# A change to a kernel

A Trainium2 kernel in raw Bass. Each change is traced through the code before it is run; then its result is given, and at the end why.

## The inputs

From the reference program:

~~~python
D_MODEL = 1024
BATCH = 1
SEQ = 256
DEPTH = 1
DEC_BATCH = 1
DEC_SEQ = 64
PAST_LEN = 128
CHUNK = 64
QBLOCK = 128
GLA_HEADS = 4
GLA_DK = D_MODEL // 8
GLA_DV = D_MODEL // 4
GLA_LOW_RANK = 16
GLA_TAU = 16.0
SB_HEADS = 16
SB_DH = D_MODEL // SB_HEADS
N_GROUPS = 4
EXPERTS_PER_GROUP = 8
N_EXPERTS = N_GROUPS * EXPERTS_PER_GROUP
TOP_K_IN_GROUP = 2
EXPERT_FF = D_MODEL // 2
DEEPNORM_ALPHA = (2.0 * DEPTH) ** 0.25
DEEPNORM_BETA = (8.0 * DEPTH) ** -0.25
LN_EPS = 1e-5
GLA_QK = GLA_HEADS * GLA_DK
GLA_V = GLA_HEADS * GLA_DV
SB_W = SB_HEADS * SB_DH
IN_SPLITS = (GLA_QK, GLA_QK, GLA_V, GLA_V, GLA_LOW_RANK, SB_W, SB_W, SB_W, D_MODEL, D_MODEL)
IN_WIDTH = sum(IN_SPLITS)
IN_OFFSETS = tuple(int(o) for o in np.cumsum(IN_SPLITS)[:-1])
kernel_name = "streaming_gla_stickbreak_hmoe"
~~~

The reference program's inputs, by name, type and shape:

~~~text
x_prompt: float32 [1, 256, 1024]
x_sample: float32 [1, 64, 1024]
cache_sb_k: float32 [1, 1, 128, 16, 64]
cache_sb_v: float32 [1, 1, 128, 16, 64]
state_gla: float32 [1, 1, 4, 128, 256]
c_prompt: float32 [1, 1024]
c_sample: float32 [1, 1024]
w_cond: float32 [1, 1024, 6144]
b_cond: float32 [1, 6144]
w_in: float32 [1, 1024, 8208]
w_gla_a2: float32 [1, 16, 512]
b_gla_a: float32 [1, 512]
gla_norm_g: float32 [1, 4, 256]
w_branch_a: float32 [1, 1024, 1024]
w_branch_b: float32 [1, 1024, 1024]
w_out: float32 [1, 1024, 1024]
ln1_g: float32 [1, 1024]
ln1_b: float32 [1, 1024]
w_group: float32 [1, 1024, 4]
b_group: float32 [1, 4]
w_router: float32 [1, 1024, 32]
b_router: float32 [1, 32]
w_exp_gate: float32 [1, 32, 1024, 512]
w_exp_up: float32 [1, 32, 1024, 512]
w_exp_down: float32 [1, 32, 512, 1024]
ln2_g: float32 [1, 1024]
ln2_b: float32 [1, 1024]
~~~

## The kernel

This version passes the check below. Parts that the changes do not touch are left out, as marked.

~~~python
from contextlib import ExitStack
import concourse.bass as bass
from concourse import mybir
F32 = mybir.dt.float32
F32R = mybir.dt.float32r
BF16 = mybir.dt.bfloat16
I32 = mybir.dt.int32
ALU = mybir.AluOpType
ACT = mybir.ActivationFunctionType
AXX = mybir.AxisListType.X
P = 128
D = 1024
KT = D // P
SEQ, DSEQ, PAST = 256, 64, 128
T = SEQ + DSEQ
TR = (128, 128, 64)
TC = (slice(0, 128), slice(128, 256), slice(256, 320))
GH, DK, DV = 4, 128, 256
# ... lines 19 to 21 left out
E = NG * EPG
FF = 512
FT = FF // P
EPS = 1e-5
ALPHA = 2.0 ** 0.25
# ... lines 27 to 33 left out
CB = 512
CW = KT * CB
DENSE_RING = 2
HI_SLOT, COND_SLOT = 2, 3
# ... lines 38 to 45 stand in the diff
    groups, chunks, turns = [], [], []
    def chunk(matrix, col, slot=None):
        if slot is None:
            slot = sum(c[2] < DENSE_RING for c in chunks) % DENSE_RING
        chunks.append((matrix, col, slot))
    def cond(c, slot=None):
# ... lines 52 to 58 left out
    def project(name, i, matrix, first, engine="act"):
# ... lines 60 to 70 left out
    for name, first, n in (("qa", 0, 4), ("ka", 512, 4), ("va", 1024, 8)):
# ... lines 72 to 74 left out
    for name, first in (("qb", 3088), ("kb", 4112), ("vb", 5136)):
# ... lines 76 to 79 left out
    for name, first in (("ga", 2048), ("gta", 6160), ("gtb", 7184)):
        for i in range(KT):
            project(name, i, "in", first)
            if n % 3 == 1:
# ... lines 84 to 97 stand in the diff
    return sum(g[2] == engine for g in GROUPS[:upto + 1])
def build(nc, a, out):
    ctx = ExitStack()
    with ctx:
        def sb(name, shape, dt=F32, stack=ctx):
            return stack.enter_context(nc.sbuf_tensor(name, shape, dt))
        def sem(name):
            return ctx.enter_context(nc.semaphore(name))
        ident = sb("ident", [P, P])
        ones = sb("ones", [P, P])
# ... lines 108 to 124 left out
        mod = sb("mod", [P, 6 * KT, 2])
        total = sb("total", [P, GH])
        eps_col = sb("eps_col", [P, 1])
        stats = sb("stats", [P, 12, 12])
        mv = sb("mv", [P, 12, 2])
# ... lines 130 to 134 left out
        w_lo = [sb(f"w_lo{i}", [P, KT, CB], F32R, s0_) for i in range(DENSE_RING)]
        w_hi = sb("w_hi", [P, KT, CB], F32R, s0_)
        s0_.close()
        ring = [sb(f"ring{i}", [P, CW]) for i in range(DENSE_RING + 1)]
# ... lines 139 to 148 left out
        s0 = sb("s0", [P, GH, DV], F32, s1)
        s1_ = ExitStack()
        w_lra_hi = sb("w_lra_hi", [P, KT, RANK], F32R, s1_)
# ... lines 152 to 157 stand in the diff
        h_lo1 = sb("h_lo1", [P, KT, T], F32R, s1_)
        s1_.close()
        obT = sb("obT", [P, KT, T], F32, s1)
# ... lines 161 to 166 left out
        s1_ = ExitStack()
# ... lines 168 to 171 left out
        s1_ = ExitStack()
# ... lines 173 to 190 left out
        m_hi = sb("m_hi", [P, KT, T], F32R, s2_)
        m_lo = sb("m_lo", [P, KT, T], F32R, s2_)
# ... lines 193 to 202 left out
        ones_r = sb("ones_r", [P, P], F32R, s2_)
        s2_.close()
        oa_lo = sb("oa_lo", [P, KT, T], F32R, s2)
# ... lines 206 to 214 stand in the diff
        hf = sb("hf", [P, 3, D])
        x2n = hf
        gf_rows = sb("gf_rows", [P, 2, D])
# ... lines 218 to 239 left out
        s4 = ExitStack()
        ln1 = sb("ln1", [P, 2, D], F32, s4)
        s4.close()
        xrow = [sb(f"xrow{i}", [P, CB]) for i in range(3)]
        xg = hf[:, 1, 0:CB].rearrange("p (q c s) -> p q c s", q=4, c=2)
        gs = hf[:, 0, 0:FF]
# ... lines 246 to 251 stand in the diff
        ybuf = nc.dram_tensor("expert_rows", [4 * T, CB], F32, kind="Internal").ap()
        hbuf = nc.dram_tensor("expert_inputs", [2 * T, CB], F32, kind="Internal").ap()
        bank = [ctx.enter_context(nc.psum_tensor(f"bank{i}", [P, 512], F32)) for i in range(8)]
        names = """const_ready rows_in x_in lra_in misc_in vecs_in x1_in cols_t silu_ready mod_ready xn_ready xn_t xt_ready
            h_dve h_act h_pool hi_ready lo_ready lra_hi lra_lo h_moved ob_hi_ready ob_lo_ready cond_in
# ... lines 257 to 263 stand in the diff
            scattered1 scattered2 index_ps weighted summed_pool gated_pool comb_in0 comb_in1 comb_in2 vcol_ready
            pcol_ready fin_ready stored act_chain dve_chain pool_chain gla_stored rstd_ready nrm_sum pe_passed
            pool_passed""".split()
        S = {n: sem(n) for n in names}
# ... lines 268 to 271 left out
            def add(self, ins):
                self.n += 1
                return ins.then_inc(self.s, 1)
            def done(self):
                self.eng.wait_ge(self.s, self.n)
        def consumed(i):
            return S["proj_ready"], max(n for n, g in enumerate(GROUPS) if g[3] == i) + 1
        USED = ("gu_ps", "gu_ps", "down_ps")
        def arrived(i):
            slot = DENSE[i][2]
            return (S["cond_in"] if slot == COND_SLOT else chunk_in[slot]), 16 * sum(c[2] == slot for c in DENSE[:i + 1])
# ... lines 283 to 293 stand in the diff
            def expert_chunk(e, q, slot):
                s = chunk_in[slot]
                dst = ring[slot]
                if q < 2:
                    w = (a["w_exp_gate"], a["w_exp_up"])[q][0]
                    src = w[bass.ds(e, 1)].rearrange("e (p k) n -> p (e k n)", k=KT)
                    sp.dma_start(dst[:, :], src).then_inc(s, 16)
                else:
                    src = a["w_exp_down"][0][bass.ds(e, 1)].rearrange("e (p f) n -> p (e f n)", f=FT)
                    sp.dma_start(dst[:, :], src).then_inc(s, 16)
            sp.dma_start(rows[0:8, :], a["c_prompt"].rearrange("a (k p) -> (a k) p", p=P)).then_inc(S["rows_in"], 16)
            sp.dma_start(rows[8:16, :], a["c_sample"].rearrange("a (k p) -> (a k) p", p=P)).then_inc(S["rows_in"], 16)
            sp.dma_start(rows[16:64, :], a["b_cond"].rearrange("a (k p) -> (a k) p", p=P)).then_inc(S["rows_in"], 16)
# ... lines 307 to 312 stand in the diff
            for i in sorted(range(ND), key=freed):
                name, c0, slot = DENSE[i]
                before = [n for n in range(i) if DENSE[n][2] == slot]
                if before:
                    sp.wait_ge(*consumed(before[-1]))
# ... lines 318 to 341 stand in the diff
                        sp.wait_ge(S[USED[q]], it * 3 + (r + 1))
                        expert_chunk(it * 3 + (3 + r), q, base(r) + q)
            for e in (30, 31):
                for q in range(3):
                    sp.wait_ge(S[USED[q]], e - 2)
                    expert_chunk(e, q, base(e) + q)
            sp.wait_ge(S["plan_ready"], 1)
            n_over = sp.value_load(plan_i[0:1, 2 * OVER:2 * OVER + 1], min_val=0, max_val=OVER)
            with sp.If(n_over > 0):
                with sp.Fori(0, n_over) as i:
                    e = sp.value_load(plan_i[0:1, bass.ds(i, 1)], min_val=0, max_val=E - 1)
                    for q in range(3):
                        sp.wait_ge(S[USED[q]], i + E)
# ... lines 355 to 359 left out
        def _(pool):
# ... lines 361 to 413 left out
            for j in range(ROUNDS):
                ch.done()
                lo, hi = E * j, E * j + E
# ... lines 417 to 423 left out
            def rest(upto):
                while rests[0] < min(upto, len(PROJECTIONS)):
                    n = rests[0]
                    slot, c = DENSE[GROUPS[PROJECTIONS[n]][3]][2], slice((n % 4) * P, (n % 4 + 1) * P)
                    raw = ring[slot][:, :].rearrange("p (k n) -> p k n", k=KT)
                    pool.wait_ge(S["hi_ready"], n + 1)
                    pool.tensor_tensor(w_lo[slot][:, :, c], raw[:, :, c], w_hi[:, :, c].bitcast(F32), ALU.subtract)\
                        .then_inc(S["lo_ready"], 1)
                    rests[0] += 1
# ... lines 433 to 455 left out
            pool.dma_start(x1[:, 0:2, :], a["x_prompt"][0].rearrange("(t p) d -> p t d", p=P)).then_inc(S["x1_in"], 16)
            pool.dma_start(x1[0:64, 2, :], a["x_sample"][0]).then_inc(S["x1_in"], 16)
            rest(PROJECTIONS.index(group_index("ba", 0)) + 3)
            pool.dma_start(w_route[:, :, 0:NG], a["w_group"][0].rearrange("(k p) n -> p k n", p=P)).then_inc(S["x1_in"], 16)
            pool.dma_start(w_route[:, :, NG:NG + E], a["w_router"][0].rearrange("(k p) n -> p k n", p=P)).then_inc(S["x1_in"], 16)
# ... lines 461 to 470 stand in the diff
                    pool.wait_ge(S["xg_t"], n - 2)
                if not isinstance(n, int):
                    pool.sem_inc(S["pool_passed"], 1)
# ... lines 474 to 483 left out
            pool.wait_ge(S["norm_ready"], 3)
# ... lines 485 to 492 left out
            with pool.Fori(0, (E - 3) // 6) as it:
                for r in range(1, 7):
                    gather(it * 6 + (r + 2), (r + 2) % 6, (r + 2) % 3, True)
                    scatter(it * 6 + r, r % 6, r % 3)
# ... lines 497 to 502 stand in the diff
            pool.dma_start(ln2[:, 1, :], a["ln2_b"][0].partition_broadcast(P)).then_inc(S["vecs_in"], 16)
            scatter(E - 1, (E - 1) % 6, (E - 1) % 3)
            pool.wait_ge(S["plan_ready"], 1)
            n_over = pool.value_load(plan_i[0:1, 2 * OVER:2 * OVER + 1], min_val=0, max_val=OVER)
            with pool.If(n_over > 0):
                with pool.Fori(0, n_over) as i:
# ... lines 509 to 526 left out
            pool.tensor_tensor(y1, y1, gf_rows[:, 0, :], ALU.mult).then_inc(S["gated_pool"], 1)
        @block.scalar
        def _(act):
# ... lines 530 to 540 left out
            def take(name, i):
                n = g[0]
                assert GROUPS[n][:2] == (name, i)
                src = bank[n % PROJ_BANKS]
                act.wait_ge(S["proj_ready"], n + 1)
# ... lines 546 to 562 left out
                elif name in ("vat", "vbt"):
                    dst = va if name == "vat" else vb
                    X.activation(dst[:, 0:2, i * P:i * P + P], src[:, 0:2 * P].rearrange("p (t d) -> p t d", t=2), ACT.Copy)
                    ins = X.activation(dst[0:64, 2, i * P:i * P + P], src[0:64, 2 * P:3 * P], ACT.Copy)
                else:
                    dst = {"ga": ga, "gta": gta, "gtb": gtb}[name]
# ... lines 569 to 579 left out
            act.wait_ge(S["nrm_sum"], 1)
# ... lines 581 to 588 left out
            def modulate(k):
                for g_, c in ((0, slice(0, SEQ)), (1, slice(SEQ, T))):
                    ch.add(X.activation(htmp[k][:, c], htmp[k][:, c], ACT.Identity, bias=mod[:, k, g_:g_ + 1],
                                        scale=mod[:, KT + k, g_:g_ + 1]))
# ... lines 593 to 603 left out
            def high(n):
                if n >= len(PROJECTIONS):
                    return
                i = GROUPS[PROJECTIONS[n]][3]
                c = slice((n % 4) * P, (n % 4 + 1) * P)
                act.wait_ge(*arrived(i))
                if n >= 4:
                    act.wait_ge(S["proj_ready"], PROJECTIONS[n - 4] + 1)
                raw = ring[DENSE[i][2]][:, :].rearrange("p (k n) -> p k n", k=KT)
                X.activation(w_hi[:, :, c], raw[:, :, c], ACT.Copy).then_inc(S["hi_ready"], 1)
# ... lines 614 to 653 left out
            act.wait_ge(S["taken_act"], taken_count(group_index("vbt", 7), "act"))
# ... lines 655 to 664 left out
            act.wait_ge(S["nrm_sum"], 2)
            deviation(0, 12)
            def soft(h):
# ... lines 668 to 675 left out
                X.activation(b[:, :], b[:, :], ACT.Ln, bias=1.0).then_inc(S["l_ready"], 1)
# ... lines 677 to 695 left out
            first = PROJECTIONS.index(g[0])
            act.wait_ge(S["proj_ready"], g[0])
            for j in range(KT):
                act.wait_ge(S["o_taken"], j + 1)
                X.activation(ob_hi[:, j, :], obT[:, j, :], ACT.Copy).then_inc(S["ob_hi_ready"], 1)
            high(first + 3)
            act.wait_ge(S["taken_act"], g[0])
            X.activation(gtb[:, :, :], gtb[:, :, :], ACT.Sigmoid).then_inc(S["sig_ready"], 1)
            X.activation(ga[:, :, :], ga[:, :, :], ACT.Silu).then_inc(S["sig_ready"], 1)
            high(first + 4)
            X.activation(gta[:, :, :], gta[:, :, :], ACT.Sigmoid).then_inc(S["sig_ready"], 1)
            for j in range(KT):
                if j >= 2:
                    high(first + 3 + j)
                act.wait_ge(S["oa_ready"], j + 1)
                X.activation(oa_hi[:, j, :], ga[:, j, :], ACT.Copy).then_inc(S["oa_hi_ready"], 1)
# ... lines 712 to 753 stand in the diff
            act.wait_ge(S["ex_in"], 2)
            X.activation(r1[:, 5, :], r1[:, 4, :], ACT.Exp).then_inc(S["ex_out"], 1)
# ... lines 756 to 758 left out
            def rows_out(n, b, before):
                act.wait_ge(S["down_ps"], n + 1)
                if before is not None:
                    act.wait_ge(S[f"scattered{b}"], before * 16)
                X.activation(ystage[b][:, :], bank[3][:, :], ACT.Copy).then_inc(S["ys_ready"], 1)
            def step(n, b, before):
                silu(n)
                rows_out(n, b, before)
# ... lines 767 to 777 stand in the diff
            n_over = act.value_load(plan_i[0:1, 2 * OVER:2 * OVER + 1], min_val=0, max_val=OVER)
            with act.If(n_over > 0):
                with act.Fori(0, n_over) as i:
# ... lines 781 to 785 left out
            for t in range(3):
                m = TR[t]
                act.wait_ge(S[f"comb_in{t}"], 16)
                for k in range(2 if t == 1 else 1):
                    y = comb[t][0:m, k * D:k * D + D]
                    X.activation(y, y, ACT.Copy, scale=wts[0:m, k, t:t + 1]).then_inc(S["weighted"], 1)
            for i, t in enumerate(LAST_ORDER):
                act.wait_ge(S["nrm_sum"], 9 + i)
                deviation(t, 1)
            for i, t in enumerate(LAST_ORDER):
                act.wait_ge(S["fin_ready"], i + 1)
                dst = out["y_prompt"][0][t * P:t * P + P, :] if t < 2 else out["y_sample"][0]
                act.dma_start(dst, x1[0:TR[t], t, :]).then_inc(S["stored"], 16)
            act.wait_ge(S["stored"], 16 * 5)
        @block.tensor
        def _(pe):
            mm = nc.tensor.matmul
            cur = [0]
            def chunk():
                while DENSE[cur[0]][0] != "cond":
                    cur[0] += 1
                i = cur[0]
                pe.wait_ge(*arrived(i))
                cur[0] += 1
                return (cond_slot if DENSE[i][2] == COND_SLOT else ring[DENSE[i][2]])[:, :].rearrange("p (k n) -> p k n", k=KT)
            pe.wait_ge(S["const_ready"], 1)
            pe.wait_ge(S["rows_in"], 64)
            nc.tensor.transpose(bank[7][:, 0:72], rows[0:72, :], ident[0:72, 0:72]).then_inc(S["cols_t"], 1)
            g = [0]
            def free_bank():
                n = g[0]
                if n >= PROJ_BANKS:
                    who = GROUPS[n - PROJ_BANKS][2]
                    pe.wait_ge(S["taken_act" if who == "act" else "taken_dve"], taken_count(n - PROJ_BANKS, who))
                return bank[n % PROJ_BANKS]
            def close(ins):
                g[0] += 1
                ins.then_inc(S["proj_ready"], 1)
# ... lines 824 to 831 left out
            def cond_turn():
                n = max(i for i in range(g[0]) if GROUPS[i][0] == "cr")
                pe.wait_ge(S["taken_act"], taken_count(n, "act"))
# ... lines 835 to 840 left out
            def value_turn(name, i):
                pe.wait_ge(S["taken_act"], taken_count(group_index(name[:2], i), "act"))
# ... lines 843 to 871 left out
            def feat(x_hi, x_lo):
                n = PROJECTIONS.index(g[0])
                b = free_bank()
                pe.wait_ge(S["lo_ready"], n + 1)
                close(three(b[:, 0:T], slice((n % 4) * P, (n % 4 + 1) * P), w_hi, w_lo[DENSE[GROUPS[g[0]][3]][2]], x_hi, x_lo))
# ... lines 877 to 996 left out
            def rest(h):
                z, s = bank[4 + h % 4], (sp_hi[h % 2], sp_lo[h % 2])
                pe.wait_ge(S["sp_ready"], h + 1)
                for part in s:
                    mm(z[:, :], tri_r[:, :], part[:, :], start=False, stop=False, skip_group_check=True)
                for i, part in enumerate(s):
                    mm(z[:, 128:256], ones_r[:, :], part[:, 256:384], start=False, stop=False, skip_group_check=True)
                    last = mm(z[:, 384:448], ones_r[:, :], part[:, 448:512], start=False, stop=(i == 1), skip_group_check=True)
                last.then_inc(S["rest_ready"], 1)
# ... lines 1006 to 1050 left out
            for i in range(KT):
# ... lines 1052 to 1055 left out
                if i % 2:
                    pe.wait_ge(S["gfr_in"], i // 2 + 1)
                    if i == 1:
                        pe.wait_ge(S["kb_tok"], 6)
                    else:
                        pe.wait_ge(S["gf_ready"], i // 2)
                    mm(bank[5][:, :], ones[:, :], diag[:, :], start=True, stop=True).then_inc(S["gfr_ps"], 1)
                if i == 0:
                    pe.wait_ge(S["on_ready"], 1)
                if i >= 2:
                    pe.wait_ge(S["oa_ready"], i - 1)
                else:
                    pe.wait_ge(S["o_taken"], KT)
                for t in range(3):
                    n = TR[t]
                    last = nc.tensor.transpose(bank[3 + i % 2][:, TC[t]], on[0:n, t, i * P:i * P + P], ident[0:n, 0:n])
                last.then_inc(S["on_t"], 1)
            pe.wait_ge(S["gf_ready"], 4)
            pe.wait_ge(S["oa_lo_ready"], KT)
# ... lines 1075 to 1094 stand in the diff
                    last = nc.tensor.transpose(b[0:TR[t], j * P:j * P + P], h2T[:, 4 * c + j, TC[t]], ident[:, :])
                last.then_inc(S["hb_t"], 1)
            def turn_norm(t):
                m = TR[t]
                pe.wait_ge(S["norm_ready"], t + 1)
                if t == 2:
                    pe.wait_ge(S["h2_act"], 2)
                for c in range(2):
                    for j in range(4):
                        k = 4 * c + j
                        last = nc.tensor.transpose(bank[NORM_BANKS[t][c]][:, j * P:j * P + m],
                                                   x2n[0:m, t, k * P:k * P + P], ident[0:m, 0:m])
                    last.then_inc(S["norm_t"], 1)
            def logits(t):
                for k in range(KT):
                    last = mm(bank[0][0:NG + E, TC[t]], w_route[:, k, :], h2T[:, k, TC[t]], start=(k == 0),
                              stop=(k == KT - 1), skip_group_check=True)
# ... lines 1112 to 1135 stand in the diff
                for u in range(t):
                    mm(r, ones_b[:, :], chosen[:, u, :], start=(u == 0), stop=False)
                mm(r, tri_b[:, :], chosen[:, t, :], start=(t == 0), stop=True)
# ... lines 1139 to 1144 left out
            def index(n):
                pe.wait_ge(S["onehot_ready"], n + 1)
                if not isinstance(n, int) or n:
                    pe.wait_ge(S["sidx_ready"], n)
                for t in range(3):
                    m = TR[t]
                    last = mm(bank[5][:, 0:2], onehot[0:m, t, :], vcol[0:m, t, :], start=(t == 0), stop=(t == 2))
                last.then_inc(S["index_ps"], 1)
# ... lines 1153 to 1197 left out
            index(0)
            index(1)
            pe.wait_ge(S["pick_ready"], 1)
            mm(bank[4][:, 64:64 + OVER], q_rep[:, :], pick[:, :], start=True, stop=True)
            mm(bank[4][0:1, 96:96 + OVER], q_iota[:, 0:1], pick[:, :], start=True, stop=True)
# ... lines 1203 to 1214 stand in the diff
            turn_hidden(E - 1)
            down(E - 1, base(E - 1), last_use)
            n_over = pe.value_load(plan_i[0:1, 2 * OVER:2 * OVER + 1], min_val=0, max_val=OVER)
            with pe.If(n_over > 0):
                with pe.Fori(0, n_over) as i:
# ... lines 1220 to 1229 left out
        def _(dve):
            V = nc.vector
            ch = Chain(dve, S["dve_chain"])
            def tile_stats(i0, src, n):
                for c in range(2):
                    ch.add(V.bn_stats(stats[0:n, i0, 6 * c:6 * c + 6], src[:, c * 512:c * 512 + 512]))
                ch.done()
                return V.bn_aggr(mv[0:n, i0, :], stats[0:n, i0, :])
# ... lines 1238 to 1256 left out
            last.then_inc(S["nrm_sum"], 1)
# ... lines 1258 to 1264 left out
            def take_mod(first, n):
# ... lines 1266 to 1270 left out
                V.tensor_scalar(mod[:, 32:40, :], mod[:, 32:40, :], 1.0, None, ALU.add).then_inc(S["mod_ready"], 1)
            for i in range(4):
                dve.wait_ge(S["xn_t"], i + 1)
                for r in range(2):
                    V.tensor_copy(pd[r][:, i, 0:SEQ], bank[3 + i][:, r * SEQ:r * SEQ + SEQ]).then_inc(S["xt_ready"], 1)
# ... lines 1276 to 1280 left out
            for j in range(2):
                dve.wait_ge(S["taken_act"], taken_count(group_index("ct", 2 + j), "act"))
# ... lines 1283 to 1287 left out
                first = KT + 4 * j
                V.tensor_scalar(mod[:, first:first + 4, :], mod[:, first:first + 4, :], 1.0, None, ALU.add)\
                    .then_inc(S["mod_ready"], 1)
                dve.wait_ge(S["mod_ready"], j + 1)
# ... lines 1292 to 1316 left out
            def log_decay(n):
                bl, br, mid = halves(bt, n)
                dl, dr, _ = halves(pd[n % 2], n)
# ... lines 1320 to 1323 left out
            def decayed(n):
                dl, dr, _ = halves(pd[n % 2], n)
# ... lines 1326 to 1328 left out
            def masked(n):
# ... lines 1330 to 1336 left out
                for t in range(2):
                    dst = acc[:, t, :, :] if n == 0 else mtmp[:, t, :].rearrange("p (h t) -> p h t", h=GH)
                    last = V.tensor_tensor(dst, bank[3 + t][:, :].rearrange("p (h t) -> p h t", h=GH),
                                           mask.to_broadcast([P, GH, P]), ALU.mult)
                if n < 7:
                    dst = acc[0:64, 2, :, 0:64] if n == 0 else mtmp_s[:, :, :]
# ... lines 1343 to 1362 left out
            V.tensor_tensor(pd[1][:, :, 0:DSEQ], pd[1][:, :, 0:DSEQ], qa[:, :, SEQ:T], ALU.mult).then_inc(S["qe_ready"], 1)
            for t in range(3):
                dve.wait_ge(S["ke_t"], t + 1)
                V.tensor_copy(ket[0:TR[t], t, :], bank[3 + t][0:TR[t], :]).then_inc(S["ket_ready"], 1)
# ... lines 1367 to 1397 left out
            V.tensor_tensor(mv[:, :, 1], mv[:, :, 1], mv[:, :, 0], ALU.add).then_inc(S["nrm_sum"], 1)
            def soft_sum(h):
# ... lines 1400 to 1402 left out
                sp, hi = sp_[h % 2][:, :], sp_hi[h % 2][:, :]
# ... lines 1404 to 1408 left out
                V.tensor_tensor(sp_lo[h % 2][:, :], sp, hi.bitcast(F32), ALU.subtract).then_inc(S["sp_ready"], 1)
# ... lines 1410 to 1427 left out
            def take_keys(n):
                t, c = divmod(n, 2)
                dve.wait_ge(S["kb_t"], n + 1)
                V.tensor_copy(kbtok[0:TR[t], t, c * 512:c * 512 + 512], bank[5 + n % 3][0:TR[t], :]).then_inc(S["kb_tok"], 1)
# ... lines 1432 to 1438 left out
            dve.wait_ge(S["taken_act"], taken_count(group_index("ct", 11), "act"))
            take_mod(16, 32)
            ch.add(V.tensor_copy(ones_b[:, :], ones[:, :]))
            ch.add(V.tensor_copy(tri_b[:, :], tri_strict[:, :]))
            ch.add(V.memset(lg[:, :, :], 0.0))
# ... lines 1444 to 1450 stand in the diff
                V.tensor_tensor(oa_lo[:, j, :], ga[:, j, :], oa_hi[:, j, :].bitcast(F32), ALU.subtract)\
                    .then_inc(S["oa_lo_ready"], 1)
            def m_rest(j):
                dve.wait_ge(S["m_hi_ready"], j + 1)
                V.tensor_tensor(m_lo[:, j, :], gta[:, j, :], m_hi[:, j, :].bitcast(F32), ALU.subtract)\
                    .then_inc(S["m_lo_ready"], 1)
# ... lines 1457 to 1463 stand in the diff
            for j in range(KT):
                n = g0 + j
                dve.wait_ge(S["proj_ready"], n + 1)
                V.tensor_tensor(gtb[:, j, :], bank[n % PROJ_BANKS][:, 0:T], gtb[:, j, :], ALU.mult).then_inc(S["taken_dve"], 1)
# ... lines 1468 to 1470 left out
                if j == 0:
                    dve.wait_ge(S["sig_ready"], 2)
                dve.wait_ge(S["on_t"], j + 1)
                V.scalar_tensor_tensor(out=ga[:, j, :], in0=bank[3 + j % 2][:, 0:T], scalar=cols[:, 64 + j:65 + j],
                                       in1=ga[:, j, :], op0=ALU.mult, op1=ALU.mult).then_inc(S["oa_ready"], 1)
# ... lines 1476 to 1479 left out
            dve.wait_ge(S["sig_ready"], 3)
            for j in range(KT):
                n = g0 + KT + j
                dve.wait_ge(S["proj_ready"], n + 1)
                ins = V.tensor_tensor(gta[:, j, :], bank[n % PROJ_BANKS][:, 0:T], gta[:, j, :], ALU.mult)
                ins.then_inc(S["taken_dve"], 1)
                dve.wait_ge(S["taken_dve"], KT + j + 1)
                V.tensor_tensor(gta[:, j, :], gta[:, j, :], gtb[:, j, :], ALU.add).then_inc(S["m_ready"], 1)
# ... lines 1488 to 1512 stand in the diff
                ch.add(V.scalar_tensor_tensor(out=v, in0=v, scalar=mv[0:m, t, 0:1], in1=vec[0:m, 0, :],
                                              op0=ALU.subtract, op1=ALU.mult))
                reciprocal(n, t, 1)
# ... lines 1516 to 1521 stand in the diff
            def normed(t, n):
                m = TR[t]
# ... lines 1524 to 1538 stand in the diff
                for j in range(4):
                    k = 4 * c + j
                    last = V.tensor_scalar(h2T[:, k, TC[2]], bank[NORM_BANKS[2][c]][:, j * P:j * P + TR[2]],
                                           mod[:, 32 + k, 1:2], mod[:, 24 + k, 1:2], ALU.mult, ALU.add)
# ... lines 1543 to 1546 left out
            for t in range(3):
                V.tensor_copy(lg[0:TR[t], t, :], bank[1][0:TR[t], 40 * t:40 * t + NG + E]).then_inc(S["lg_ready"], 1)
# ... lines 1549 to 1562 left out
            V.tensor_tensor(r4[0][:, :, :], gl, wide(r1[:, 0, :], NG), ALU.subtract).then_inc(S["ex_in"], 1)
# ... lines 1564 to 1573 left out
            V.tensor_tensor(r1[:, 4, :], r1[:, 2, :], r1[:, 1, :], ALU.subtract).then_inc(S["ex_in"], 1)
# ... lines 1575 to 1593 left out
            def one_hots(n, e, shift):
# ... lines 1595 to 1598 left out
                src = pos[:, :, bass.ds(e, 1)].rearrange("p t e -> p (t e)")
                if shift is None:
                    V.tensor_copy(pcol[:, :], src).then_inc(S["pcol_ready"], 1)
                else:
                    V.tensor_scalar(pcol[:, :], src, shift, None, ALU.subtract).then_inc(S["pcol_ready"], 1)
# ... lines 1604 to 1677 left out
                tile_stats(t, x1[0:m, t, :], m).then_inc(S["nrm_sum"], 1)
# ... lines 1679 to 1703 left out
~~~

## The check

Each version is built for the chip and then run in the instruction-level simulator with its race detector on. The run must end, and the outputs must be finite and agree with the reference within bounds. A version can fail by a data race, a semaphore race, a deadlock, NaN or inf, wrong values, a read of memory that it has not written, or a refusal by the build. The simulator fills memory that was never written with NaN and refuses most reads of bytes that still belong to an earlier tile.

## Change 1, to the kernel above

~~~diff
--- before.py
+++ after.py
@@ -38,8 +38,9 @@
 RING = 9
 LAST_ORDER = (0, 2, 1)
 LEVELS = 8
-NORM_BANKS = ((3, 4), (1, 2), (3, 4))
-NORM_ORDER = (0, 1, 3, 2, 4, 5)
+OUT_SLOTS = (7, 8)
+NORM_BANKS = ((3, 4), (5, 6), (3, 4))
+ROW_BANKS = (7, 2, 5)
 COND_ORDER = (0, 2, 1, 3)
 EXTRA = ("cr", "ct", "vat", "vbt")
 def projection_groups():
@@ -84,14 +85,18 @@
                 cond(4 + n // 3, COND_SLOT)
             n += 1
     turned()
-    for name in ("bb", "ba", "out"):
+    for name in ("bb", "ba"):
         for i in range(KT):
             project(name, i, name, 0, "dve")
+    for c in range(2):
+        chunk("out", c * CB, OUT_SLOTS[c])
+    for n in range(6):
+        groups.append(("out", n, "dve", len(chunks) - 2 + n % 2))
     return groups, chunks
 GROUPS, DENSE = projection_groups()
 ND = len(DENSE)
 PROJ_BANKS = 3
-PROJECTIONS = [n for n, g in enumerate(GROUPS) if g[0] not in EXTRA + ("lra",)]
+PROJECTIONS = [n for n, g in enumerate(GROUPS) if g[0] not in EXTRA + ("lra", "out")]
 def group_index(name, i):
     return [g[:2] for g in GROUPS].index((name, i))
 def taken_count(upto, engine):
@@ -152,6 +157,9 @@
         s1_.close()
         mtmp = sb("mtmp", [P, 2, 512], F32, s1)
         mtmp_s = sb("mtmp_s", [DSEQ, GH, DSEQ], F32, s1)
+        s1_ = ExitStack()
+        out_lo = [sb(f"out_lo{i}", [P, KT, CB], F32R, s1_) for i in range(2)]
+        s1_.close()
         h_hi = sb("h_hi", [P, KT, T], F32R, s1)
         on = sb("on", [P, 3, D], F32, s1)
         s1_ = ExitStack()
@@ -206,9 +214,9 @@
         kbtok = sb("kbtok", [P, 3, D], F32, s2)
         s2.close()
         s3 = ExitStack()
+        for i in range(2):
+            sb(f"unused{i}", [P, KT, T], F32, s3)
         h2T = sb("h2T", [P, KT, T], F32, s3)
-        sb("unused", [P, KT, T], F32, s3)
-        gmT = sb("gmT", [P, KT, T], F32, s3)
         s3.close()
         ring += [sb(f"ring{i}", [P, CW]) for i in range(DENSE_RING + 1, RING)]
         x1 = sb("x1", [P, 3, D])
@@ -246,6 +254,8 @@
         ystage = [sb(f"ystage{i}", [P, CB]) for i in range(3)]
         he = sb("he", [P, FT, SLOTS])
         diag = ystage[1]
+        diag_f = hf[:, 2, 0:512]
+        gm_rows = gf_rows
         lgT = ystage[0][0:NG + E, 0:T]
         comb = [ring[3 + t // 2][:, (t % 2) * 2 * D:(t % 2 + 1) * 2 * D] for t in range(3)]
         ln2 = ring[5][:, 0:2 * D].rearrange("p (a d) -> p a d", a=2)
@@ -257,7 +267,7 @@
             proj_ready taken_act taken_dve xla_ps la_ready b_ps b_ready dec_ready exp_ready pd_ready lev_ps
             lev_taken lev_added kd_ready ke_ready ke_t ket_ready st_ps st_ready qe_ready go_ps go_ready ck_t
             ck_ready z_ready l_ready sp_ready rest_ready w_ready o_ready o_taken kb_t kb_tok on_ready on_t
-            oa_ready oa_hi_ready oa_lo_ready sig_ready m_ready m_hi_ready m_lo_ready gm_t gm_added norm_ready
+            wo_hi wo_lo_pool wo_lo_dve oa_ready oa_hi_ready oa_lo_ready sig_ready m_ready m_hi_ready m_lo_ready norm_ready
             norm_t hf_out gathered0 gathered1 gathered2 sidx_ready h2_dve h2_act lgt_ps lgt_ready lg_ps lg_ready ex_in ex_out rank_in rank_ps hb_t hb_ready
             flag_ready xr_ps pick_ready plan_ps plan_ready gfr_in gfr_ps gf_ready onehot_ready
             xg_t xg_ready gu_ps gs_ready hrow_ready he_t he_ready down_ps ys_ready scattered0
@@ -283,11 +293,16 @@
         def base(e):
             return 3 * (-e % 3)
         def expert_use(s, turn):
-            before = sum(c[2] == s for c in DENSE) if s <= HI_SLOT else 0
+            before = sum(c[2] == s for c in DENSE) if s != COND_SLOT else 0
             return 16 * (before + turn + 1)
         USES = [len(range(b, E, 3)) for b in range(3)]
         SRC = {"cond": a["w_cond"][0], "in": a["w_in"][0], "ba": a["w_branch_a"][0], "bb": a["w_branch_b"][0],
                "out": a["w_out"][0]}
+        def out_piece(q):
+            c, cols_ = q // 4, slice(q % 4 * P, q % 4 * P + P)
+            raw = ring[OUT_SLOTS[c]][:, :].rearrange("p (k n) -> p k n", k=KT)
+            return raw[:, :, cols_], out_hi[c][:, :, cols_], out_lo[c][:, :, cols_]
+        out_hi = (w_lo[0], w_hi)
         block = ctx.enter_context(nc.Block())
         @block.sync
         def _(sp):
@@ -307,6 +322,8 @@
             sp.dma_start(rows[64:72, :], a["gla_norm_g"].rearrange("a h (j p) -> (a h j) p", p=P)).then_inc(S["rows_in"], 16)
             def freed(i):
                 before = [n for n in range(i) if DENSE[n][2] == DENSE[i][2]]
+                if DENSE[i][2] in OUT_SLOTS:
+                    return group_index("bb", KT - 1) + 1
                 if DENSE[i][2] == COND_SLOT and len(before) == 1:
                     return group_index("ga", 0)
                 return consumed(before[-1])[1] if before else 0
@@ -318,24 +335,26 @@
                 if slot == COND_SLOT and len(before) == 1:
                     sp.wait_ge(S["go_ps"], 6)
                     sp.wait_ge(S["st_ready"], 4)
+                if slot in OUT_SLOTS:
+                    sp.wait_ge(S["proj_ready"], group_index("bb", KT - 1) + 1)
+                    sp.wait_ge(S["on_t"], KT)
                 src = SRC[name].rearrange("(k p) n -> p k n", p=P)[:, :, c0:c0 + CB]
                 dst = cond_slot if slot == COND_SLOT else ring[slot]
                 sp.dma_start(dst[:, :].rearrange("p (k n) -> p k n", k=KT), src).then_inc(arrived(i)[0], 16)
-            sp.wait_ge(S["proj_ready"], group_index("bb", KT - 1) + 1)
-            sp.wait_ge(S["on_t"], KT)
+            sp.wait_ge(S["proj_ready"], group_index("ba", KT - 1) + 1)
+            expert_chunk(0, 1, 1)
+            expert_chunk(2, 2, 5)
+            sp.wait_ge(S["stored"], 32)
+            expert_chunk(1, 0, 6)
+            sp.wait_ge(*consumed(ND - 2))
+            expert_chunk(0, 0, 0)
             expert_chunk(1, 1, 7)
+            sp.wait_ge(*consumed(ND - 1))
+            expert_chunk(0, 2, 2)
             expert_chunk(1, 2, 8)
-            for q in range(3):
-                sp.wait_ge(*consumed(max(n for n in range(ND) if DENSE[n][2] == q) if q < DENSE_RING else ND - 1))
-                expert_chunk(0, q, q)
-            sp.wait_ge(S["stored"], 32)
-            sp.wait_ge(*consumed(ND - 1))
-            expert_chunk(1, 0, 6)
-            sp.wait_ge(S["gm_t"], 6)
+            expert_chunk(2, 0, 3)
+            sp.wait_ge(S["hb_t"], 6)
             expert_chunk(2, 1, 4)
-            expert_chunk(2, 2, 5)
-            sp.wait_ge(S["hb_t"], 6)
-            expert_chunk(2, 0, 3)
             with sp.Fori(0, E // 3 - 1) as it:
                 for r in range(3):
                     for q in range(3):
@@ -461,10 +480,20 @@
             rest(PROJECTIONS.index(group_index("ba", 0)) + 4)
             pool.dma_start(b_route[0:NG, :], a["b_group"].rearrange("a n -> n a")).then_inc(S["x1_in"], 16)
             pool.dma_start(b_route[NG:NG + E, :], a["b_router"].rearrange("a n -> n a")).then_inc(S["x1_in"], 16)
-            rest(PROJECTIONS.index(group_index("out", 0)))
+            rest(len(PROJECTIONS))
             pool.dma_start(ln1[:, 0, :], a["ln1_g"][0].partition_broadcast(P)).then_inc(S["vecs_in"], 16)
             pool.dma_start(ln1[:, 1, :], a["ln1_b"][0].partition_broadcast(P)).then_inc(S["vecs_in"], 16)
-            rest(len(PROJECTIONS))
+            for q in range(6):
+                pool.wait_ge(S["wo_hi"], q + 1)
+                raw, hi, lo = out_piece(q)
+                pool.tensor_tensor(lo, raw, hi.bitcast(F32), ALU.subtract).then_inc(S["wo_lo_pool"], 1)
+            def gate_diagonals(n):
+                g_, c = divmod(n, 2)
+                if n:
+                    pool.wait_ge(S["gfr_ps"], 4 + n)
+                pool.tensor_tensor(diag_f.rearrange("p (j i) -> p j i", j=4), ident[:, :].unsqueeze(1).to_broadcast([P, 4, P]),
+                                   mod[:, 40 + 4 * c:44 + 4 * c, g_].unsqueeze(2).to_broadcast([P, 4, P]), ALU.mult)\
+                    .then_inc(S["gfr_in"], 1)
             def gather(n, r, b, before):
                 pool.wait_ge(S["sidx_ready"], n + 1)
                 if before:
@@ -497,6 +526,8 @@
             for n in range(1 + (E - 3) // 6 * 6, E - 2):
                 gather(n + 2, (n + 2) % 6, (n + 2) % 3, True)
                 scatter(n, n % 6, n % 3)
+                if n >= E - 6:
+                    gate_diagonals(n - (E - 6))
             scatter(E - 2, (E - 2) % 6, (E - 2) % 3)
             pool.wait_ge(S["down_ps"], E - 2)
             pool.dma_start(ln2[:, 0, :], a["ln2_g"][0].partition_broadcast(P)).then_inc(S["vecs_in"], 16)
@@ -712,42 +743,50 @@
             act.wait_ge(S["kb_tok"], 6)
             act.dma_start(out["sb_k_prompt"][0, 0].rearrange("(t p) h d -> p t (h d)", p=P), kbtok[:, 0:2, :]).then_inc(S["stored"], 16)
             act.dma_start(out["sb_k_sample"][0, 0].rearrange("s h d -> s (h d)"), kbtok[0:64, 2, :]).then_inc(S["stored"], 16)
+            def high_out(q):
+                raw, hi, _ = out_piece(q)
+                act.wait_ge(*arrived(ND - 2 + q // 4))
+                act.wait_ge(S["proj_ready"], group_index("ba", 3 if q < 4 else q) + 1)
+                X.activation(hi, raw, ACT.Copy).then_inc(S["wo_hi"], 1)
             for j in range(KT):
-                high(first + KT + 3 + j)
+                if j < 5:
+                    high(first + KT + 3 + j)
+                for q in {4: (0,), 5: (1, 2), 6: (3, 4), 7: (5, 6)}.get(j, ()):
+                    high_out(q)
                 if j == 0:
                     act.wait_ge(S["oa_lo_ready"], KT)
                 act.wait_ge(S["m_ready"], j + 1)
                 X.activation(m_hi[:, j, :], gta[:, j, :], ACT.Copy).then_inc(S["m_hi_ready"], 1)
-            for j in range(KT - 3):
-                high(first + 2 * KT + 3 + j)
-            def modulated(t):
+            high_out(7)
+            def modulated(t, c):
                 g_, m = t // 2, TR[t]
-                for c in range(2):
-                    act.wait_ge(S["norm_t"], 2 * t + c + 1)
-                    for j in range(4):
-                        k = 4 * c + j
-                        last = X.activation(h2T[:, k, TC[t]], bank[NORM_BANKS[t][c]][:, j * P:j * P + m], ACT.Identity,
-                                            bias=mod[:, 24 + k, g_:g_ + 1], scale=mod[:, 32 + k, g_:g_ + 1])
-                    last.then_inc(S["h2_act"], 1)
+                act.wait_ge(S["norm_t"], 2 * t + c + 1)
+                for j in range(4):
+                    k = 4 * c + j
+                    last = X.activation(h2T[:, k, TC[t]], bank[NORM_BANKS[t][c]][:, j * P:j * P + m], ACT.Identity,
+                                        bias=mod[:, 24 + k, g_:g_ + 1], scale=mod[:, 32 + k, g_:g_ + 1])
+                last.then_inc(S["h2_act"], 1)
             def modulated_rows(n):
                 t, c = divmod(n, 2)
                 act.wait_ge(S["hb_t"], n + 1)
                 dst = hf[0:TR[t], t, :].rearrange("r (b p q) -> r p b q", b=2, q=4)[:, 64 * c:64 * c + 64]
-                X.activation(dst, bank[5 + n % 3][0:TR[t], :].rearrange("r (p b q) -> r p b q", b=2, q=4), ACT.Copy)\
+                X.activation(dst, bank[ROW_BANKS[n % 3]][0:TR[t], :].rearrange("r (p b q) -> r p b q", b=2, q=4), ACT.Copy)\
                     .then_inc(S["hb_ready"], 1)
                 if c:
                     act.wait_ge(S["hb_ready"], n + 1)
                     act.dma_start(hbuf[2 * P * t:2 * P * t + 2 * TR[t], :].rearrange("(p c) d -> p (c d)", c=2),
                                   hf[0:TR[t], t, :]).then_inc(S["hf_out"], 16)
-            for n, i in enumerate(NORM_ORDER):
+            def deviate(n, i):
                 act.wait_ge(S["nrm_sum"], 3 + n)
                 deviation(i, 1)
-                if i == 4:
-                    modulated(0)
-            modulated_rows(0)
-            modulated_rows(1)
-            modulated(1)
-            for n in range(2, 6):
+            for n, i in enumerate((0, 3, 1, 4, 2)):
+                deviate(n, i)
+            modulated(0, 0)
+            modulated(0, 1)
+            modulated(1, 0)
+            deviate(5, 5)
+            modulated(1, 1)
+            for n in range(6):
                 modulated_rows(n)
             act.wait_ge(S["ex_in"], 1)
             X.activation(r4[1][:, :, :], r4[0][:, :, :], ACT.Exp).then_inc(S["ex_out"], 1)
@@ -767,11 +806,16 @@
             act.wait_ge(S["hf_out"], 48)
             for e in range(3):
                 step(e, e, None)
-            with act.Fori(0, (E - 4) // 3) as it:
+            with act.Fori(0, (E - 7) // 3) as it:
                 for r in range(3, 6):
                     step(it * 3 + r, r % 3, it + 1)
-            for e in range(3 + (E - 4) // 3 * 3, E - 1):
+            for e in range(3 + (E - 7) // 3 * 3, E - 1):
                 step(e, e % 3, e // 3)
+                if e >= E - 5:
+                    n = e - (E - 5)
+                    act.wait_ge(S["gfr_ps"], 5 + n)
+                    X.activation(gf_rows[:, n // 2, n % 2 * 512:n % 2 * 512 + 512], bank[0][:, :], ACT.Copy)\
+                        .then_inc(S["gf_ready"], 1)
             silu(E - 1)
             rows_out(E - 1, (E - 1) % 3, (E - 1) // 3)
             act.wait_ge(S["plan_ready"], 1)
@@ -1075,20 +1119,20 @@
             for i in range(KT):
                 feat(oa_hi, oa_lo)
             pe.wait_ge(S["m_lo_ready"], KT)
-            for i in range(KT):
-                feat(m_hi, m_lo)
             for n in range(6):
                 t, c = divmod(n, 2)
-                b = bank[5 + n % 3]
-                pe.wait_ge(S["taken_dve"], 2 * KT + 4 * c + 4)
-                if n >= 3:
-                    pe.wait_ge(S["gm_added"], n - 2)
-                for j in range(4):
-                    last = nc.tensor.transpose(b[0:TR[t], j * P:j * P + P], gmT[:, 4 * c + j, TC[t]], ident[:, :])
-                last.then_inc(S["gm_t"], 1)
+                b = free_bank()[0:TR[t], :]
+                if n < 2:
+                    pe.wait_ge(S["wo_lo_pool"], 4 + 2 * c)
+                    pe.wait_ge(S["wo_lo_dve"], 2 * c)
+                for k in range(KT):
+                    mm(b, m_hi[:, k, TC[t]], out_hi[c][:, k, :], start=(k == 0), stop=False)
+                    mm(b, m_lo[:, k, TC[t]], out_hi[c][:, k, :], start=False, stop=False)
+                    last = mm(b, m_hi[:, k, TC[t]], out_lo[c][:, k, :], start=False, stop=(k == KT - 1))
+                close(last)
             def turn_modulated(n):
                 t, c = divmod(n, 2)
-                b = bank[5 + n % 3]
+                b = bank[ROW_BANKS[n % 3]]
                 if n >= 3:
                     pe.wait_ge(S["hb_ready"], n - 2)
                 for j in range(4):
@@ -1112,24 +1156,25 @@
                 return last
             pe.wait_ge(S["x1_in"], 96)
             turn_norm(0)
+            turn_norm(1)
+            pe.wait_ge(S["taken_dve"], taken_count(group_index("out", 5), "dve"))
             pe.wait_ge(S["h2_act"], 2)
             logits(0)
-            pe.wait_ge(S["gm_added"], 6)
             turn_modulated(0)
             turn_modulated(1)
-            turn_norm(1)
-            turn_norm(2)
             pe.wait_ge(S["h2_act"], 4)
             logits(1)
+            turn_norm(2)
+            turn_modulated(2)
+            turn_modulated(3)
             pe.wait_ge(S["h2_dve"], 2)
             logits(2).then_inc(S["lgt_ps"], 1)
-            turn_modulated(2)
             pe.wait_ge(S["lgt_ready"], 1)
             for t in range(3):
                 nc.tensor.transpose(bank[1][0:TR[t], 40 * t:40 * t + NG + E], lgT[:, TC[t]], ident[0:NG + E, 0:NG + E])\
                     .then_inc(S["lg_ps"], 1)
-            for n in range(3, 6):
-                turn_modulated(n)
+            turn_modulated(4)
+            turn_modulated(5)
             pe.wait_ge(S["rank_in"], 1)
             for t in range(3):
                 r = bank[1][:, E * t:E * t + E]
@@ -1203,12 +1248,18 @@
             mm(bank[4][0:1, 128:129], flags[:, 0:1], ones[:, 0:1], start=True, stop=True).then_inc(S["plan_ps"], 1)
             turn_rows(0, 0, 16)
             step(0, 0, lambda s: expert_use(s, 0), 1, 16)
-            with pe.Fori(0, (E - 5) // 3) as it:
+            with pe.Fori(0, (E - 8) // 3) as it:
                 for r in range(1, 4):
                     step(it * 3 + r, base(r), lambda s, r=r: it * 16 + expert_use(s, r // 3),
                          (r + 1) % 3, it * 16 + 16 * ((r + 1) // 3 + 1))
-            for e in range(1 + (E - 5) // 3 * 3, E - 1):
+            for e in range(1 + (E - 8) // 3 * 3, E - 1):
                 step(e, base(e), lambda s, e=e: expert_use(s, e // 3), (e + 1) % 3, 16 * ((e + 1) // 3 + 1), e < E - 2)
+                if e >= E - 5:
+                    n = e - (E - 5)
+                    pe.wait_ge(S["gfr_in"], 5 + n)
+                    if n:
+                        pe.wait_ge(S["gf_ready"], 4 + n)
+                    mm(bank[0][:, :], ones[:, :], diag_f, start=True, stop=True).then_inc(S["gfr_ps"], 1)
             last_use = lambda s: expert_use(s, (E - 1) // 3)
             pe.wait_ge(S["plan_ready"], 1)
             gate_up(E - 1, base(E - 1), last_use)
@@ -1444,7 +1495,7 @@
             def diagonals(n):
                 g_, c = divmod(n, 2)
                 V.tensor_tensor(diag[:, :].rearrange("p (j i) -> p j i", j=4), ident[:, :].unsqueeze(1).to_broadcast([P, 4, P]),
-                                mod[:, 40 + 4 * c:44 + 4 * c, g_].unsqueeze(2).to_broadcast([P, 4, P]), ALU.mult)\
+                                mod[:, 16 + 4 * c:20 + 4 * c, g_].unsqueeze(2).to_broadcast([P, 4, P]), ALU.mult)\
                     .then_inc(S["gfr_in"], 1)
             def oa_rest(j):
                 dve.wait_ge(S["oa_hi_ready"], j + 1)
@@ -1457,7 +1508,7 @@
             def take_gate_rows(n):
                 g_, c = divmod(n, 2)
                 dve.wait_ge(S["gfr_ps"], n + 1)
-                V.tensor_copy(gf_rows[:, g_, c * 512:c * 512 + 512], bank[5][:, :]).then_inc(S["gf_ready"], 1)
+                V.tensor_copy(gm_rows[:, g_, c * 512:c * 512 + 512], bank[5][:, :]).then_inc(S["gf_ready"], 1)
             diagonals(0)
             dve.wait_ge(S["sig_ready"], 1)
             g0 = group_index("bb", 0)
@@ -1488,25 +1539,23 @@
                 if j:
                     m_rest(j - 1)
             m_rest(KT - 1)
-            dve.wait_ge(S["mod_ready"], 3)
-            for j in range(KT):
-                n = g0 + 2 * KT + j
-                src = bank[n % PROJ_BANKS]
+            for q in (6, 7):
+                dve.wait_ge(S["wo_hi"], q + 1)
+                raw, hi, lo = out_piece(q)
+                V.tensor_tensor(lo, raw, hi.bitcast(F32), ALU.subtract).then_inc(S["wo_lo_dve"], 1)
+            dve.wait_ge(S["x1_in"], 96)
+            def residual(t, c):
+                m, n, h = TR[t], g0 + 2 * KT + 2 * t + c, slice(c * 512, c * 512 + 512)
                 dve.wait_ge(S["proj_ready"], n + 1)
-                V.tensor_scalar(gmT[:, j, 0:SEQ], src[:, 0:SEQ], mod[:, 16 + j, 0:1], None, ALU.mult)
-                V.tensor_scalar(gmT[:, j, SEQ:T], src[:, SEQ:T], mod[:, 16 + j, 1:2], None, ALU.mult)\
-                    .then_inc(S["taken_dve"], 1)
-            dve.wait_ge(S["x1_in"], 96)
-            def residual(t):
-                m = TR[t]
-                for c in range(2):
-                    n = 2 * t + c
-                    v = x1[0:m, t, c * 512:c * 512 + 512]
-                    dve.wait_ge(S["gm_t"], n + 1)
-                    V.scalar_tensor_tensor(out=v, in0=v, scalar=ALPHA, in1=bank[5 + n % 3][0:m, :], op0=ALU.mult,
-                                           op1=ALU.add).then_inc(S["gm_added"], 1)
-                dve.wait_ge(S["gm_added"], 2 * t + 2)
-                tile_stats(t, x1[0:m, t, :], m).then_inc(S["nrm_sum"], 1)
+                V.tensor_tensor(hf[0:m, t, h], bank[n % PROJ_BANKS][0:m, :], gm_rows[0:m, t // 2, h], ALU.mult)                    .then_inc(S["taken_dve"], 1)
+                dve.wait_ge(S["taken_dve"], taken_count(n, "dve"))
+                ch.add(V.scalar_tensor_tensor(out=x1[0:m, t, h], in0=x1[0:m, t, h], scalar=ALPHA, in1=hf[0:m, t, h],
+                                              op0=ALU.mult, op1=ALU.add))
+                ch.done()
+                ch.add(V.bn_stats(stats[0:m, t, 6 * c:6 * c + 6], x1[0:m, t, h]))
+                if c:
+                    ch.done()
+                    V.bn_aggr(mv[0:m, t, :], stats[0:m, t, :]).then_inc(S["nrm_sum"], 1)
             def affine(t, n, vec):
                 m = TR[t]
                 v = x1[0:m, t, :]
@@ -1516,6 +1565,7 @@
                 return V.scalar_tensor_tensor(out=v, in0=v, scalar=rstd[0:m, t:t + 1], in1=vec[0:m, 1, :],
                                               op0=ALU.mult, op1=ALU.add)
             def mixed(t, n):
+                dve.wait_ge(S["nrm_sum"], n)
                 ch.add(affine(t, n, ln1))
                 ch.done()
                 tile_stats(3 + t, x1[0:TR[t], t, :], TR[t]).then_inc(S["nrm_sum"], 1)
@@ -1524,15 +1574,18 @@
                 reciprocal(n, 3 + t, 1)
                 V.tensor_scalar(x2n[0:m, t, :], x1[0:m, t, :], mv[0:m, 3 + t, 0:1], rstd[0:m, 3 + t:4 + t],
                                 ALU.subtract, ALU.mult).then_inc(S["norm_ready"], 1)
-            residual(0)
-            residual(1)
+            residual(0, 0)
+            residual(0, 1)
             dve.wait_ge(S["vecs_in"], 32)
             mixed(0, 3)
-            residual(2)
-            mixed(1, 4)
-            normed(0, 5)
-            mixed(2, 6)
-            normed(1, 7)
+            residual(1, 0)
+            normed(0, 4)
+            residual(1, 1)
+            mixed(1, 5)
+            residual(2, 0)
+            normed(1, 6)
+            residual(2, 1)
+            mixed(2, 7)
             normed(2, 8)
             for c in range(2):
                 dve.wait_ge(S["norm_t"], 5 + c)
~~~

### Trace

1. Hunks in order.
- Constants: `OUT_SLOTS = (7, 8)`, new `NORM_BANKS`, `ROW_BANKS = (7, 2, 5)`.
- Groups: "out" becomes six dve groups over two chunks.
- Allocation: `out_lo` (2 × 16 KiB) in `s1`; `h2T` now follows two unused tiles; `gmT` goes. Aliases `diag_f`, `gm_rows` arrive.
- Semaphores: `wo_hi`, `wo_lo_pool`, `wo_lo_dve` in; `gm_t`, `gm_added` out. `expert_use` and `out_piece` change.
- SP: new load order and waits.
- Pool: residue pieces 0..5, `gate_diagonals`.
- ACT: `high_out`, split `modulated`, new deviation order, gate-row copies.
- PE: row-form out products, reordered transposes, gate products in bank 0.
- DVE: `diagonals` from mod 16, pieces 6 and 7, new `residual` and order.

2. Projection indices. Without "out", PROJECTIONS holds 16+24+24+16 = 80. `first` is 64 for bb, so `high(first + KT + 3 + j)` for j=0..4 covers 75..79, ending at ba 7. Pool runs `rest(len(PROJECTIONS))`. Nothing is left uncomputed.

3. Weight high parts. ba 0..3 use slot 0 and ba 4..7 slot 1. `out_hi = (w_lo[0], w_hi)`. Pieces 0..3 wait for ba 3, the last reader of `w_lo[0]`. Piece q=4..7 waits for ba q; ba 4 is projection 76, column 0 of `w_hi`, the same column as piece 4. The write-after-read is ordered.

4. Does ACT block itself? At j=7 it waits for ba 6 in `high_out(6)` before `m_hi[7]`. By then j=6 has passed `m_ready` 7, so ba 6 was closed. `high_out(7)` waits for ba 7, after `m_ready` 8. The DVE waits `wo_hi` 7 and 8 only after `m_rest(KT-1)`. No cycle.

5. Low parts and slots 7, 8. PE at n=0 waits `wo_lo_pool` 4, and at n=1 6 and `wo_lo_dve` 2; later n follow in PE order. `out_lo` spans 32 KiB beginning where `h_hi` begins, with `on` 10 KiB further. SP waits `on_t` KT before slots 7 and 8, which suggests `on` lies there. Does `out_lo` then overlie the raw chunks? The same scheme holds for `w_lo`, which shares its address with `ring0` and `ring1` because `s0_` closes just before the ring, and the subtraction is in place. An exact overlay of `out_lo` on rings 7 and 8 would be right likewise; an offset would corrupt raw columns. The sizes before `mtmp` are left out, so the offset cannot be formed and no fault follows from printed lines. `on` and `h_hi` themselves are finished: ba follows every `on_t` in PE order.

6. Reloads. Slot 1 after ba 7: `w_lo[1]` is no longer read. Slots 0 and 7 after `consumed(ND-2)`, which is out 4, the last even group; slots 2 and 8 after out 5. The readers of those operands are then done. Slot 3 is loaded after out 5, before `h2T` is finished; `h2T` moves to 20..30 KiB, inside slot 4's 16..32 KiB if slot 3 begins at that base, and slot 4 still waits `hb_t` 6. Slot 5 loses its wait for `stored`; whether `kbtok` reaches it is in left-out lines. Slots 7 and 8 received one dense load, and `expert_use` now counts it, so the first expert there waits 32.

7. Out products. Bank reuse runs through `free_bank`: out 0 waits for ba 5's take, and out 3 for out 0's. The product is at most [128, 512] fp32, exactly one 2 KiB bank, as the Trainium skill's PSUM page allows. Each group starts with `start=(k == 0)` and closes at k=7. PE's `gf_ready` 4 wait precedes out 0, so `gm_rows` is complete before `residual` passes `proj_ready`.

8. Residual order. `nrm_sum` rises 3 (tile 0), 4 (0 normed), 5, 6, 7, 8. ACT deviates 0, 3, 1, 4, 2, 5 in that order, and reciprocal numbers 3..8 match `mixed(0,3)`, `normed(0,4)`, `mixed(1,5)`, `normed(1,6)`, `mixed(2,7)`, `normed(2,8)`. The product in `hf` is awaited through `taken_dve` and the x1 update through `ch.done()`. The removed `mod_ready` 3 wait: later DVE completions are awaited in between, and the skill states the Vector queue is strict FIFO; the deciding `take_mod` lines are left out.

9. Possible stall: ACT's `deviate(4, 2)` precedes `modulated(0, 0)`. It needs `residual(2, 1)`, hence out 5, which needs only out 2's take. `normed(1, 6)` needs the fourth deviation, already done. `modulated(1, 0)` needs `norm_t` 3, and `turn_norm(1)` is ahead of PE's `h2_act` wait. Then `deviate(5, 5)` frees `normed(2, 8)`. It runs through.

10. Banks. `turn_norm(1)` uses 5 and 6; `turn_modulated(2)` reuses 5 after `h2_act` 4. `turn_norm(2)` reuses 3 and 4 after `h2_act` 2. Banks 0 and 2 follow the `taken_dve` wait for out 5. `turn_modulated(3..5)` wait `hb_ready` 1..3. Then `index(0)` writes bank 5, whose last reader is `modulated_rows(5)`: ACT does that before both `ex_out` steps, on which the route and one-hots rest. Ordered.

11. Gate rows late. Pool's tail is n=25..29, and diagonals come at 26..29. PE's tail is 25..30, with products at 27..30; ACT's tail is 27..30 (its loop 3..26, with `e//3` equal to `it + 1`). First trip: pool `gfr_in` 5, PE `gfr_ps` 5, ACT `gf_ready` 5. Middle: pool at n=27 waits `gfr_ps` 5, after gather(29); PE at e=28 waits `gfr_in` 6 and `gf_ready` 5. Last: pool n=29 waits 7, PE waits `gfr_in` 8 and `gf_ready` 7. Gathers for the next step precede each diagonal, so no ring of waits shows. The earlier four increments are DVE's (PE's on `gfr_ps`) and ordered before these.

12. `diag_f` is `hf[:, 2]`, apart from `xg` and `gs` in rows 1 and 0; its last old read is the store counted by `hf_out`, which ACT awaits before its first step. GpSimd reads only SBUF here. Bank 0 inside the expert steps is in left-out lines; `down` is seen in bank 3 and index in 5.

13. No certain fault is found. The riskiest new access is `out_lo` over the raw out chunks; PE's `wo_lo_pool` and `wo_lo_dve` waits order its reads, while its address depends on unseen sizes. Early loads into slots 5 and 6 come second. A pass is the forecast, with the overlay as the main doubt.

Verdict before the run: it passes the check (chance of passing: 66 in 100).

### Result

The version passed the check. It also gave the right result on a Trainium2 chip.

## Why change 1 passed

A near version failed with a data race:

~~~text
RaceCondition: Single-core race (core 0)
READ(mv) without proper synchronization with prior op WRITE(mv) which is DVE instruction #320, but this READ is only synchronized with DVE instructions through #319.
Prior Instruction I-6496 : DVE BNStatsAggregate wait:S[dve_chain]>=88 out=[dt.float32@mv_set:[[24, 128], [1, 2]]] in=[dt.float32@stats_set:[[144, 128], [1, 12]]]  update:S[nrm_sum]++1
[cut]
~~~

From that version to this one:

~~~diff
--- before.py
+++ after.py
@@ -41,5 +41,5 @@
 OUT_SLOTS = (7, 8)
 NORM_BANKS = ((3, 4), (5, 6), (3, 4))
-ROW_BANKS = (7, 1, 2)
+ROW_BANKS = (7, 2, 5)
 COND_ORDER = (0, 2, 1, 3)
 EXTRA = ("cr", "ct", "vat", "vbt")
@@ -1566,4 +1566,5 @@
                                               op0=ALU.mult, op1=ALU.add)
             def mixed(t, n):
+                dve.wait_ge(S["nrm_sum"], n)
                 ch.add(affine(t, n, ln1))
                 ch.done()
~~~

The easiest place to break is the Vector engine's own read of `mv`. `residual(0, 1)` ends with `V.bn_aggr(...).then_inc(S["nrm_sum"], 1)`, outside the chain, and `mixed(0, 3)` follows at once. Its `affine` takes `mv[0:m, t, 0:1]` as a scalar. Without the added line, only `vecs_in` is awaited between the two.

`dve.wait_ge(S["nrm_sum"], n)` closes the gap. The aggregates of tiles 0, 1 and 2 bring the count to 3, 5 and 7, which are the arguments of the three `mixed` calls.

The near version lacks that line. The other line that differs, `ROW_BANKS`, picks PSUM banks and does not touch `mv`. Its message names a 128-partition `BNStatsAggregate` on `mv` that raises `nrm_sum`, DVE #320, and a read ordered only through #319. The reader is cut; it is likely `affine` in `mixed(0, 3)` or `mixed(1, 5)`.

The kernel before the change had no such wait, but there `residual(1)` stood between tile 0's aggregate and `mixed(0, 3)`, and its waits covered later Vector work. Likewise `residual(2)` preceded `mixed(1, 4)`, and `mixed(1, 4)` preceded `mixed(2, 6)`.

The rule is in both the message and the Trainium skill's VectorE page: queue order does not make a same-engine read-after-write safe, and a `[P,1]` statistic used as the next scalar was measured stale.

The trace in hindsight. The forecast was right, but the deciding line was never tested. Step 8 comes nearest: it counts `nrm_sum` as 3 to 8 correctly and closes the `hf` product and the x1 update, yet never asks what orders `bn_aggr`'s write of `mv` before `affine` reads it. No step states a falsehood. Recounted and sound: 80 projections, the 32 awaited for slots 7 and 8, Pool's tail 25..29, the PE and ACT products at 27..30. Step 5 (address of `out_lo`, and `w_lo` over `ring0` and `ring1`), step 6 (`kbtok` and slot 5), step 8 (`take_mod`) and step 12 (bank 0) rested on left-out lines. The passing run settles those doubts for this version, and the chip result agrees.

To carry over. When a reordering puts a Vector statistic directly before the Vector instruction that takes it as a scalar, check for a wait on that statistic's own increment, since intervening work that used to cover it may have moved.
